# A change to a kernel

A Trainium2 kernel in raw Bass. Each change is traced through the code before it is run; then its result is given, and at the end why.

## The inputs

From the reference program:

~~~python
D_MODEL = 1024
BATCH = 1
SEQ = 512
DEPTH = 2
MEM_LEN = 256
ROPE_THETA = 10000.0
EPS = 1e-6
Q_BLOCK = 128
MAX_POS_OFFSET = 4096
DIFF_HEADS = 8
DIFF_HEAD_DIM = 64
DIFF_V_DIM = 2 * DIFF_HEAD_DIM
DIFF_QK_W = DIFF_HEADS * 2 * DIFF_HEAD_DIM
DIFF_V_W = DIFF_HEADS * DIFF_V_DIM
MLA_HEADS = 8
MLA_Q_LORA = 384
MLA_KV_LORA = 256
MLA_NOPE_DIM = 64
MLA_ROPE_DIM = 32
MLA_V_DIM = 64
MLA_QK_DIM = MLA_NOPE_DIM + MLA_ROPE_DIM
MLA_V_W = MLA_HEADS * MLA_V_DIM
CROSS_HEADS = 4
CROSS_HEAD_DIM = 128
CROSS_W = CROSS_HEADS * CROSS_HEAD_DIM
N_BRANCHES = 3
D_FF = 4 * D_MODEL
IN_SIZES = (DIFF_QK_W, DIFF_QK_W, DIFF_V_W, MLA_Q_LORA, MLA_KV_LORA + MLA_ROPE_DIM, CROSS_W, N_BRANCHES * D_MODEL)
IN_WIDTH = sum(IN_SIZES)
D_MIX = D_MODEL
W_GROUP = D_MIX // 4
HEAD_DIM = 64
ROT_DIM = HEAD_DIM // 4
ROPE_THETA_2 = 500000.0
DSA_HEADS = W_GROUP // HEAD_DIM
IDX_HEADS = 8
IDX_DIM = 32
IDX_ROT = IDX_DIM // 4
DSA_TOPK = 256
NSA_HEADS = W_GROUP // HEAD_DIM
CMP_LEN = 32
def setup_inputs(seed=0):
    out = dict(first_inputs(seed))
    for name, value in second_inputs(seed + 1).items():
        if name != "x":
            out[name + "_2"] = value
    return out
def setup_inputs(seed=0):
    import zlib
    import numpy as np
    out = dict(_drawn_inputs(seed))
    spreads = {}
    factors = {'g_mix': 4.753,
     'b_gate': 8.0,
     'diff_q_gain': 8.0,
     'diff_k_gain': 7.863,
     'diff_lambda': 3.702,
     'diff_out_gain': 7.744,
     'mla_qa_gain': 8.0,
     'mla_kva_gain': 8.0,
     'mla_q_gain': 8.0,
     'mla_k_gain': 8.0,
     'mem_gain': 8.0,
     'cross_q_gain': 8.0,
     'cross_k_gain': 8.0,
     'g_mlp': 2.876,
     'pe_cmp_2': 64.0,
     'norm_w_2': 4.89,
     'w_cmp_k_2': 8.0,
     'w_cmp_v_2': 3.893,
     'pool_scale_2': 8.0}
    for name, (base, spread) in spreads.items():
        noise = np.random.default_rng([zlib.crc32(name.encode()), seed]).standard_normal(out[name].shape)
        drawn = base * np.exp(spread * noise) if base else spread * noise
        out[name] = __import__('jax').numpy.asarray(drawn.astype(out[name].dtype))
    for name, factor in factors.items():
        out[name] = (out[name] * factor).astype(out[name].dtype)
    return out
~~~

## The kernel

This version passes the check below. Parts that the changes do not touch are left out, as marked.

~~~python
from contextlib import ExitStack
import math
import numpy as np
import concourse.bass as bass
from concourse import mybir
F32 = mybir.dt.float32
BF16 = mybir.dt.bfloat16
F32R = mybir.dt.float32r
I32 = mybir.dt.int32
ALU = mybir.AluOpType
ACT = mybir.ActivationFunctionType
AX = mybir.AxisListType
P = 128
SEQ, D, DEPTH, MEM = 512, 1024, 2, 256
TT = SEQ // P
KC = D // P
W512 = 512
EPS = 1e-6
NEG = -1e30
MARK = -3e38
DH, DHD = 8, 64
# ... lines 22 to 28 left out
NCMP, CLEN, CSTR = 31, 32, 16
# ... lines 30 to 42 left out
class Order:
    def __init__(self, groups):
        self.groups = groups
        self.names = list(groups)
        hosts = [n for n in self.names if "inside" not in groups[n] and "beside" not in groups[n]]
        self.half = {n: k % 2 for k, n in enumerate(hosts)}
        self.half |= {n: self.half[groups[n]["beside"]] for n in self.names if "beside" in groups[n]}
        self.half |= {n: 1 - self.half[groups[n]["inside"]] for n in self.names if n not in self.half}
    def index(self, name):
        return self.names.index(name)
    def emptied(self, name):
        upto = self.names[:self.index(name) + 1]
        return (sum(self.groups[n]["by"] == "act" for n in upto),
                sum(self.groups[n]["by"] == "dve" for n in upto))
def program(nc, io, out):
    ctx = ExitStack()
    with ctx:
        def sb(name, shape, dt=F32):
            return ctx.enter_context(nc.sbuf_tensor(name, shape, dt))
        def sem(name):
            return ctx.enter_context(nc.semaphore(name))
# ... lines 64 to 71 left out
            "parts": sb("weight_parts", [P, PARTS, 2, W512], F32R),
            "zero": sb("zero", [P, 1]),
            "warm": sb("warm", [P, 1]),
            "x_squares": sb("x_squares", [P, 3, TT]),
            "probs": sb("probs", [P, 3, 2, W512]),
            "probs_t": sb("probs_key_major", [P, 2, 2, W512]),
            "ident": sb("ident", [P, P]),
            "ident16": sb("ident16", [P, P], BF16),
            "causal16": sb("causal16", [P, P], BF16),
            "causal": sb("causal", [P, P]),
            "cmp16": sb("cmp_mask16", [P, TT, NCMP], BF16),
            "rope": sb("rope_tables", [P, TT, 96]),
            "small": sb("small", [P, 2128]),
# ... lines 85 to 89 left out
        for name, where, at, chunks, width in (("memt", "outs_at", 4096, KC, MEM), ("ot", "arena_at", 0, 16, SEQ),
                                               ("ut", "arena_at", 0, 16, SEQ), ("latt", "outs_at", 0, 5, SEQ),
                                               ("mrg", "outs_at", 0, KC, SEQ)):
            m[name] = [nc.alloc_sbuf_tensor_at(f"{name}_{part}", [P, chunks, width], F32R,
# ... lines 94 to 103 stand in the diff
            signals[n]["slab_landed"] = [sem(f"slab_landed{i}_{n}") for i in range(SLOTS)]
        layer_sems = range(signals[0]["slab_high"].num, signals[-1]["slab_landed"][-1].num + 1)
        run_layers(nc, block_one, io, m, signals)
        nc.gpsimd.sem_clear(layer_sems)
        nc.all_engine_barrier()
        run_layers(nc, block_two, io, m, signals)
def run_layers(nc, make, io, m, signals):
# ... lines 111 to 113 left out
    with nc.Block() as block:
        @block.sync
        def _(sp):
            for part in layers:
                part.program["sync"](sp)
        @block.gpsimd
        def _(pool):
            for part in layers:
                part.program["gpsimd"](pool)
        @block.tensor
        def _(pe):
            for part in layers:
                part.program["tensor"](pe)
        @block.scalar
        def _(act):
            for part in layers:
                part.program["scalar"](act)
        @block.vector
# ... lines 132 to 208 stand in the diff
    "high_written",
    "banks_full",
    "act_emptied", "dve_emptied",
    "mean_squares", "roots",
    "small_loaded",
    "h_normed", "h_normed_act", "row_scaled", "row_squares", "x_added", "tile_full",
# ... lines 215 to 221 stand in the diff
TWO_SEMS = (
    "index_relu", "index_added", "a_ready", "b_ready", "blocks_ready", "cmp_ready", "chosen", "pooled",
    "w_small", "pool_mixed", "gated",
    "gain_landed", "left_gained", "rooted", "row_ready", "left_out", "right_out", "stored",
)
class Programs:
    def __init__(self, layer):
        self.layer, self.program = layer, {}
# ... lines 230 to 239 left out
class Layer:
    def __init__(self, nc, m, s, groups, layer, prev):
        self.nc, self.m, self.s, self.groups, self.layer, self.prev = nc, m, s, groups, layer, prev
        self.order = Order(groups)
        self.slabs = slabs_of(groups)
        self.slab_at = {key: n for n, key in enumerate(self.slabs)}
        self.last = [None, None]
        self.highs = 0
        self.high_by_act = ()
        self.first_wait = {}
    def banks(self, name):
        k = self.order.half[name]
        return self.m["ps"][:, 4 * k + (2 if "beside" in self.groups[name] else 0):4 * k + 4, :]
    def last_before(self, n, of):
        return max(k for k in range(len(self.prev.slabs)) if k % of == n % of)
# ... lines 255 to 262 stand in the diff
                sp.wait_ge(self.prev.s["slab_split"], self.last_before(n, SLOTS) + 1)
            c0, width = g["cols"]
            r0, per = g.get("row0", 0) + k * P, per_slab(g)
            src = g["w"][self.layer:self.layer + 1, r0:r0 + per * P, c0:c0 + width]
            sp.dma_start(self.m["ring"][:, n % SLOTS, 0:per * width].rearrange("p (k n) -> p k n", k=per),
                         src.rearrange("a (k p) n -> p (a k) n", p=P)).then_inc(self.s["slab_landed"][n % SLOTS], 16)
# ... lines 269 to 285 left out
    def split_slabs(self, pool, between=None):
        for n, (name, k) in enumerate(self.slabs):
            if between and (name, k) in between:
                between[name, k]()
            raw, high, low = self.parts_of(n)
            if n not in self.high_by_act:
                self.wait_slab(pool, n)
                self.nc.gpsimd.tensor_tensor(high, raw, self.m["zero"][:].broadcast_to([P, raw.shape[1]]),
                                             ALU.add).then_inc(self.s["slab_high"], 1)
            pool.wait_ge(self.s["slab_high"], n + 1)
            self.nc.gpsimd.tensor_tensor(low, raw, high.bitcast(F32), ALU.subtract).then_inc(self.s["slab_split"], 1)
    def write_slab_highs(self, act, numbers):
        for n in numbers:
            raw, high, _ = self.parts_of(n)
            self.wait_slab(act, n)
            act.wait_ge(self.s["slab_high"], n)
            self.nc.scalar.activation(high, raw, ACT.Copy).then_inc(self.s["slab_high"], 1)
    def emptied(self, eng, name):
        a, d = self.order.emptied(name)
        if a:
            eng.wait_ge(self.s["act_emptied"], a)
        if d:
            eng.wait_ge(self.s["dve_emptied"], d)
    def begin(self, pe, name):
        half = self.order.half[name]
        if "beside" not in self.groups[name]:
            if self.last[half]:
# ... lines 313 to 315 left out
        self.last[half] = name
        if half in self.first_wait:
            pe.wait_ge(*self.first_wait.pop(half))
    def attend(self, pe, A, lo, hi, before_turns=None, projection=None, finished=None, every=1):
# ... lines 320 to 329 left out
        parts = [(0, A.scores), (3, A.turn), (4, A.weight)]
# ... lines 331 to 341 left out
    def project(self, pe, name, act, before=None):
        self.begin(pe, name)
        g, banks, parts = self.groups[name], self.banks(name), self.m["parts"]
        width, chunks, at = g["cols"][1], g["chunks"], g.get("at", 0)
        per = per_slab(g)
        for k in range(0, chunks, per):
            n = self.slab_at[name, k]
            if before and k in before:
                before[k]()
            tiles = g.get("tiles", TT) if g["major"] == "token" else width // P
            if "by_tile" in g and k + per == chunks:
                self.last_slab_by_tile(pe, g, n, k, banks, act).then_inc(self.s["banks_full"], 1)
                break
            for i, (a, b) in enumerate(((0, 0), (1, 0), (0, 1))):
                if i != 1:
                    pe.wait_ge(self.s["slab_split" if b else "slab_high"], n + 1)
                for j in range(per):
                    w, h = parts[:, n % PARTS, b, j * width:(j + 1) * width], act[a][:, at + k + j, :]
                    ends = dict(start=k + j == 0 and i == 0, stop=k + j == chunks - 1 and i == 2)
                    for t in range(tiles):
                        cut = slice(t * P, (t + 1) * P)
                        if g["major"] == "token":
                            last = self.nc.tensor.matmul(banks[:, t, 0:width], h[:, cut], w, **ends)
                        else:
                            last = self.nc.tensor.matmul(banks[:, t, :], w[:, cut], h, **ends)
            last.then_inc(self.s["banks_full" if k + per == chunks else "parts_free"], 1)
# ... lines 368 to 376 left out
    def turn(self, pe, name, tiles, per_bank=W512):
        self.begin(pe, name)
        banks = self.banks(name)
        for bank, col, src in tiles:
# ... lines 381 to 383 left out
                last = self.nc.tensor.transpose(dst, src, self.m["ident"][:])
            else:
                last = self.nc.tensor.matmul(dst, src, self.m["ident"][:], start=True, stop=True)
# ... lines 387 to 405 left out
    def add_left(self, dve, name, junk, scale=None):
        v, x, sq = self.nc.vector, self.m["x"], self.m["x_squares"]
# ... lines 408 to 411 left out
            v.tensor_tensor(x[:, :, 0:W512], self.banks(name), x[:, :, 0:W512], ALU.add).then_inc(self.s["dve_emptied"], 1)
# ... lines 413 to 416 left out
    def add_right(self, dve, name, times, scale=None):
# ... lines 418 to 432 left out
        x, sq = self.m["x"], self.m["x_squares"]
# ... lines 434 to 438 left out
        v, sq = self.nc.vector, self.m["x_squares"]
# ... lines 440 to 456 left out
    def norm_last(self, act, stat, rows, dst):
        act.wait_ge(self.s["row_scaled"], 1)
        t = TT - 1
        self.nc.scalar.activation(dst[:, t, :], rows[:, t, :], ACT.Copy, scale=stat[:, t:t + 1]).then_inc(self.s["h_normed_act"], 1)
# ... lines 461 to 464 left out
    def full(self, eng, name):
        eng.wait_ge(self.s["banks_full"], self.order.index(name) + 1)
    def write_high(self, name, pieces):
        self.full(self.nc.scalar, name)
        for high, low, src, gain in pieces:
            self.nc.scalar.activation(high, src, ACT.Copy, scale=gain).then_inc(self.s["high_written"], 1)
    def write_low(self, name, pieces, per_bank=1):
        for i, (high, low, src, gain) in enumerate(pieces):
            if i % per_bank == 0:
                self.highs += per_bank
                self.nc.vector.wait_ge(self.s["high_written"], self.highs)
            last = self.nc.vector.scalar_tensor_tensor(low, src, gain, high.bitcast(F32), ALU.mult, ALU.subtract)
        last.then_inc(self.s["dve_emptied"], 1)
class Attention:
    def __init__(self, nc, m, s, units):
        self.nc, self.m, self.s, self.units = nc, m, s, units
    def round(self, i, lo, hi, parts, ahead=0):
# ... lines 482 to 491 left out
        return self.m["probs"][:, u % 3, :, 0:32 * a["tiles"]].rearrange("p j (t n) -> p j t n", n=32)[:, :, :, 0:a["width"]]
    def scores_by_tile(self, u):
        pe, a, last = self.nc.tensor, self.units[u], None
# ... lines 495 to 497 left out
        for t in range(a["tiles"]):
# ... lines 499 to 506 left out
        src = self.m["ps"][:, 2 * (u % 2):2 * (u % 2) + 2, 0:32 * a["tiles"]].rearrange("p j (t n) -> p j t n", n=32)[:, :, :, 0:a["width"]]
        out = a["stats"][:, 0]
        v.tensor_reduce(out, src, AX.X, ALU.max, negate=True)
# ... lines 510 to 512 left out
        v.tensor_tensor(self.by_tile(u), src, bc(out, [P, 2, a["tiles"], a["width"]], 3), ALU.add).then_inc(self.s["maxed"], 1)
# ... lines 514 to 525 left out
        v.tensor_tensor(p_, p_, bc(r, [P, 2, a["tiles"], a["width"]], 3), ALU.mult).then_inc(self.s["scaled"], 1)
    def turn_by_tile(self, u):
        pe, a, last = self.nc.tensor, self.units[u], None
# ... lines 529 to 533 left out
            for t in range(a["tiles"]):
# ... lines 535 to 537 left out
        pe, a, last = self.nc.tensor, self.units[u], None
# ... lines 539 to 549 left out
        if "tiles" in a:
# ... lines 551 to 563 left out
        if "tiles" in a:
# ... lines 565 to 591 left out
        if "tiles" in a:
# ... lines 593 to 595 left out
        blocks, rows = max(1, a["n"] // P), min(P, a["n"])
# ... lines 597 to 628 left out
        if "tiles" in a:
# ... lines 630 to 652 left out
        if "tiles" in a:
# ... lines 654 to 657 left out
        last = dve.tensor_reduce(out, self.m["ps"][:, 2 * (u % 2):2 * (u % 2) + 2, 0:a["n"]],
                                 AX.X, ALU.max, negate=True)
        last.then_inc(self.s["maxed"], 1)
    def exp(self, u):
# ... lines 662 to 665 left out
        if "tiles" in a:
            act.activation(self.by_tile(u), self.by_tile(u), ACT.Exp).then_inc(self.s["exped"], 1)
            return
        for j in range(2):
            last = act.activation(self.m["probs"][:, u % 3, j, 0:a["n"]],
                                  self.m["ps"][:, 2 * (u % 2) + j, 0:a["n"]], ACT.Exp,
                                  bias=self.m["negmax"][:, u % 4, j:j + 1],
                                  accum_out=self.m["rowsum"][:, u % 8, j:j + 1])
        last.then_inc(self.s["exped"], 1)
    def copy(self, u):
# ... lines 676 to 679 left out
        rows, width = min(P, a["n"]), max(P, a["n"])
        if "tiles" in a:
            rows, width = a["width"], P * a["tiles"]
        if "joined" in a:
            act.activation(self.m["probs_t"][:, u % 2, 0, 0:width], self.m["ps"][:, 4 + u % 2, 0:width],
                           ACT.Copy).then_inc(self.s["turned_copied"], 1)
            return
        act.activation(self.m["probs_t"][0:rows, u % 2, :, 0:width], self.m["ps"][0:rows, 4:6, 0:width],
                       ACT.Copy).then_inc(self.s["turned_copied"], 1)
def view(buf, at, *shape):
    size = int(np.prod(shape))
    names = "abcd"[:len(shape)]
    flat = buf[:, at:at + size]
    if len(shape) == 1:
        return flat
    return flat.rearrange(f"p ({' '.join(names)}) -> p {' '.join(names)}",
                          **{n: x for n, x in zip(names[1:], shape[1:])})
class Columns:
    def __init__(self, buf):
        self.buf, self.at = buf, 0
    def take(self, *shape):
        got = view(self.buf, self.at, *shape)
        self.at += int(np.prod(shape))
        assert self.at <= self.buf.shape[1], self.at
        return got
# ... lines 705 to 708 left out
def block_one(nc, io, m, s, layer, prev):
    tok = lambda w, c0, width, chunks=KC, by="act", **kw: dict(w=w, cols=(c0, width), chunks=chunks, major="token", by=by, **kw)
    feat = lambda w, c0, chunks=KC, by="act", **kw: dict(w=w, cols=(c0, W512), chunks=chunks, major="feature", by=by, **kw)
    turned, parts = dict(by="act"), dict(by="dve")
    w_in = io["w_in"]
    groups = {
        **({} if layer else {"mem_t": dict(parts, inside="mk")}),
        "h_t0": dict(parts, inside="mk"), "mk": tok(io["w_mem_kv"], 0, W512, tiles=2),
        "h_t1": dict(parts, inside="mv"),
        "mv": tok(io["w_mem_kv"], W512, W512, tiles=2, beside="mk"),
        "xq": tok(w_in, C_XQ, W512),
        "dq0": tok(w_in, 0, W512, by="dve"), "xq_t": dict(turned, inside="dq1"), "mk_t": dict(turned, inside="dq1"),
        "dq1": tok(w_in, W512, W512, by="dve"), "dk0": tok(w_in, 2 * W512, W512, by="dve"), "dk1": tok(w_in, 3 * W512, W512),
        "lat0": tok(w_in, C_LAT, LATW // 2),
        "d_t0": dict(turned, inside="lat1"), "d_t1": dict(turned, inside="lat1"), "d_t2": dict(turned, inside="lat1"),
        "d_t3": dict(turned, inside="lat1"), "lat1": tok(w_in, C_LAT + LATW // 2, LATW // 2),
        "lat_t0": dict(parts, inside="dv0"), "lat_t1": dict(parts, inside="dv0"), "dv0": tok(w_in, C_DV, W512),
# ... lines 726 to 746 left out
    for f in range(2):
# ... lines 748 to 751 left out
        for half in range(2):
            groups[f"down{f}{half}"] = tok(io["w_mlp2"], half * W512, W512, FF // P // 2, by="dve", row0=f * FF // 2,
                                         **(dict(by_tile=True) if f and half else {}))
    L = Layer(nc, m, s, groups, layer, prev)
    full = L.full
    mk0, mv0 = L.slab_at["mk", 0], L.slab_at["mv", 0]
# ... lines 758 to 763 stand in the diff
    dv = view(arena, 16384, TT, D)
    memx = view(m["probs"][:].rearrange("p a b n -> p (a b n)"), 0, 2, D)
    memt, latt, ot, mrg, ut = m["memt"], m["latt"], m["ot"], m["mrg"], m["ut"]
    xq = view(arena, 12288, TT, W512)
    mk = view(arena, 14336, 2, W512)
    hn = view(arena, 16384, TT, D)
    xqt = view(arena, 16384, CH, SEQ)
    mkt = view(arena, 18432, CH, MEM)
    mv = view(arena, 19456, 2, W512)
# ... lines 773 to 784 left out
    sq = view(outs, 0, 4 * W512)
# ... lines 786 to 794 left out
    scratch = tabs.rearrange("p k t g d -> p (k t g d)")
    st_mem, st_h, st_d, st_lat, st_o = c.take(2), c.take(TT), c.take(TT, 32), c.take(TT, 2), c.take(TT, DH)
# ... lines 797 to 824 left out
    A = Attention(nc, m, s, units)
# ... lines 826 to 828 left out
    small = [
# ... lines 830 to 845 left out
    n_small, n_first = 16 * len(small), 1 if layer else 2
    def four(name, dst, at, gains, width=SEQ):
        return [(dst[0][:, at + c, :], dst[1][:, at + c, :], L.banks(name)[:, c, 0:width], gains(at + c)) for c in range(4)]
    col = lambda buf: (lambda k: buf[:, k:k + 1])
    split = {name: [(memt[0][:, c, :], memt[1][:, c, :], L.banks(name)[:, c // 2, (c % 2) * MEM:(c % 2 + 1) * MEM],
# ... lines 851 to 857 left out
    block = Programs(L)
    if True:
        @block.sync
        def _(sp):
# ... lines 862 to 868 stand in the diff
                pool.wait_ge(s["mla_scales"], 1)
                for src, st in ((qm, st_qm), (km, st_km)):
# ... lines 871 to 883 stand in the diff
                pe.wait_ge(s["h_normed_act"], 1)
                L.turn(pe, f"h_t{k}", [(c, t * P, hn[:, t, (4 * k + c) * P:(4 * k + c + 1) * P]) for c in range(4) for t in range(TT)])
            if layer:
# ... lines 887 to 895 stand in the diff
                pe.wait_ge(s["cross_normed"], 1)
                L.turn(pe, "xq_t", [(h, t * P, xq[:, t, h * P:(h + 1) * P]) for h in range(CH) for t in range(TT)])
            def turn_mk():
                L.turn(pe, "mk_t", [(h, t * P, mk[:, t, h * P:(h + 1) * P]) for h in range(CH) for t in range(2)])
# ... lines 900 to 936 left out
            L.project(pe, "wo0", mrg, {4 * k: lambda k=k: pe.wait_ge(s["merged"], k + 1) for k in range(2)})
# ... lines 938 to 942 left out
            def turn_left():
                L.emptied(pe, "wo0")
                turn_x(L.banks("wo0"), 0).then_inc(s["left_turned"], 1)
# ... lines 946 to 949 left out
            for f in range(2):
                for j in range(ups):
                    if f == j == 0:
                        L.project(pe, "up00", ht, {0: lambda: pe.wait_ge(s["left_split"], 1), 2: turn_right,
# ... lines 954 to 961 left out
        def _(act):
            a = nc.scalar
            emptied, root = s["act_emptied"], [0]
            def load_small(which):
                with nc.allow_non_contiguous_dma("vectors of a layer, four bytes each"):
                    for dst, src in which:
                        act.dma_start(dst, src).then_inc(s["small_loaded"], 16)
            load_small(small[:n_first])
            def roots(buf):
                root[0] += 1
                act.wait_ge(s["mean_squares"], root[0])
                a.activation(buf, buf, ACT.Sqrt).then_inc(s["roots"], 1)
            squares = [0]
            def square(name, tiles=TT):
                if squares[0]:
                    act.wait_ge(s["squares_used"], squares[0])
                squares[0] += 1
                a.activation(sq[:, 0:tiles * W512].rearrange("p (t n) -> p t n", t=tiles), L.banks(name)[:, 0:tiles, :],
                             ACT.Square).then_inc(s["squares"], 1)
            def empty(name, dst, tiles=4, width=W512):
                full(act, name)
                a.activation(dst, L.banks(name)[:, 0:tiles, 0:width], ACT.Copy).then_inc(emptied, 1)
            def scaled(name, pieces):
                full(act, name)
# ... lines 986 to 995 stand in the diff
            def high_of(name, pieces):
                full(act, name)
                for k in pieces:
# ... lines 999 to 1017 stand in the diff
            empty("xq", xq)
            roots(st_cross)
            act.wait_ge(s["lam_dots"], 1)
            a.activation(dots, dots, ACT.Exp).then_inc(s["lam_exps"], 1)
            act.wait_ge(s["small_loaded"], n_small)
            def after(g, name, following):
                first = L.slab_at[following, 0] if following else 0
                highs = (lambda a, b: L.write_slab_highs(act, range(first + a, first + b))) if following in led else lambda a, b: None
# ... lines 1026 to 1039 left out
            def square_last():
                act.wait_ge(s["squares_used"], squares[0])
                squares[0] += 1
                a.activation(sq[:, 0:TT * W512].rearrange("p (t n) -> p t n", t=TT), qk[:, :, 3 * W512:],
                             ACT.Square).then_inc(s["squares"], 1)
# ... lines 1045 to 1056 left out
            a.activation(latkv, L.banks("lat1")[:, :, rest:LATW // 2], ACT.Copy).then_inc(emptied, 1)
# ... lines 1058 to 1078 left out
            def round_out(u):
                act.wait_ge(s["weighted"], u + 1)
                h, i = units[u]["pair"], units[u]["i"]
                a.activation(od[:, i, h * P:(h + 1) * P], ps[:, 6 + u % 2, 0:P], ACT.Copy,
                             scale=m["recip"][:, u % 8, 0:1]).then_inc(s["finished"], 1)
# ... lines 1084 to 1116 left out
            for f in range(2):
                if layer == 0 and f == 1:
                    roots(st_mem)
                    act.wait_ge(s["next_gain_loaded"], 16)
                    L.write_high("next_mem_t", split["next_mem_t"])
                for j in range(ups):
                    k = f * ups + j
                    if layer == k == 0:
                        with nc.allow_non_contiguous_dma("gains of the next layer, four bytes each"):
                            act.dma_start(*mem_gain(1)).then_inc(s["next_gain_loaded"], 16)
                    full(act, f"up{f}{j}")
                    if k >= 2:
                        act.wait_ge(s["dve_emptied"], L.order.emptied(f"up{(k - 2) // ups}{(k - 2) % ups}")[1])
# ... lines 1130 to 1134 left out
                    a.activation(ut[0][:, 4 * j:4 * j + 4, :], r, ACT.Copy).then_inc(s["high_written"], 1)
            L.square_right(act, 2, hn)
        @block.vector
        def _(dve):
            v = nc.vector
            norm, used = [0], [0]
            def rstd(buf, sizes):
# ... lines 1142 to 1146 left out
                dve.wait_ge(s["roots"], norm[0])
# ... lines 1148 to 1151 left out
            def head_sums(dst, tiles, heads, width):
                used[0] += 1
                dve.wait_ge(s["squares"], used[0])
                v.tensor_reduce(dst, sq[:, 0:tiles * heads * width].rearrange("p (t h d) -> p t h d", t=tiles, h=heads),
                                AX.X, ALU.add).then_inc(s["squares_used"], 1)
            def scale_mem():
                dve.wait_ge(s["roots"], norm[0])
                v.reciprocal(st_mem, st_mem)
                v.drain()
                for t in range(2):
                    last = v.tensor_scalar(memx[:, t, :], memx[:, t, :], st_mem[:, t:t + 1], None, ALU.mult)
                last.then_inc(s["mem_normed"], 1)
            def mean_mem(src):
# ... lines 1165 to 1181 stand in the diff
            v.drain()
            v.tensor_reduce(dots, lamw, AX.X, ALU.add).then_inc(s["lam_dots"], 1)
            v.tensor_scalar(qkg[:, 0, :], qkg[:, 0, :], DHD ** -0.5, None, ALU.mult)
            v.drain()
# ... lines 1186 to 1199 left out
            dve.wait_ge(s["lam_exps"], 1)
# ... lines 1201 to 1205 left out
            def rope_diff(g, source):
                stat = st_d[:, :, 8 * g:8 * (g + 1)]
                turns = [view(outs, 2048 + 1024 * k, TT, 8, 32) for k in range(2)]
                dst = qk[:, :, W512 * g:W512 * (g + 1)].rearrange("p t (h d) -> p t h d", h=8)
# ... lines 1210 to 1213 left out
                def products():
                    head_sums(stat, TT, 8, DHD)
                    v.drain()
                    v.tensor_scalar(stat, stat, 1.0 / DHD, EPS, ALU.mult, ALU.add).then_inc(s["mean_squares"], 1)
# ... lines 1218 to 1225 left out
                    if g < 3:
                        last.then_inc(s["dve_emptied"], 1)
                    dve.wait_ge(s["roots"], norm[0])
# ... lines 1229 to 1353 left out
                    v.tensor_tensor(merging if b == 0 else gated, L.banks(name), g, ALU.mult).then_inc(s["dve_emptied"], 1)
# ... lines 1355 to 1400 left out
def block_two(nc, io, m, s, layer, prev):
    w_in, x, ht, arena, outs, ps, ident = io["w_in_2"], m["x"], m["ht"], m["arena"], m["outs"], m["ps"], m["ident"]
    tok = lambda w, c0, width, by="act": dict(w=w, cols=(c0, width), chunks=KC, major="token", by=by)
# ... lines 1404 to 1406 left out
    groups = {
        "h_t0": by_dve, "h_t1": by_dve,
        "za0": tok(w_in, 0, A_W // 2), "za1": tok(w_in, A_W // 2, A_W // 2),
        "zb0": tok(w_in, Z_B, B_W // 2),
        "a_t0": dict(turned, inside="zb1"), "a_t1": dict(turned, inside="zb1"), "zb1": tok(w_in, Z_B + B_W // 2, B_W // 2),
        "ix10": dict(turned, inside="ag"), "ix11": dict(turned, inside="ag"), "ag": feat(Z_AGATE, 256),
# ... lines 1413 to 1419 left out
    L = Layer(nc, m, s, groups, layer, prev)
    full = L.full
# ... lines 1422 to 1437 left out
    hn = view(outs, 0, TT, D)
# ... lines 1439 to 1448 left out
    st_h, sg, top8 = c.take(TT), c.take(TT, 12), c.take(8)
    units = []
    rows = (slice(0, 64), slice(64, 128))
    for p2 in range(2):
        gates = sg[:, :, 6 * p2:6 * p2 + 6].rearrange("p i (j k) -> p k j i", j=2)
        shared = dict(pair=p2, bank=6 + p2, room=0, chunk=2 + p2)
        units.append(dict(shared, kind=0, i=0, n=TT * NCMP, tiles=TT, width=NCMP, mask=(m["cmp16"], 0), last=False,
                          q=[qbt[r, p2, :] for r in rows], k=[kcmpt[r, :] for r in rows], v=[vcmp[0:NCMP, 0:HD2]] * 2,
                          gate=gates[:, 0], stats=tile_stats[:, p2]))
        for i in (3, 0, 2, 1):
            n = (i + 1) * P
            q = [qbt[r, p2, i * P:(i + 1) * P] for r in rows]
            causal = (m["causal16"][:], i * P)
# ... lines 1462 to 1474 left out
    A = Attention(nc, m, s, units)
# ... lines 1476 to 1478 left out
    small = [(norm_w, one("norm_w_2").rearrange("a (c p) -> p (a c)", p=P))]
# ... lines 1480 to 1489 left out
    split = [[(ht[0][:, 4 * k + j, :], ht[1][:, 4 * k + j, :], L.banks(f"h_t{k}")[:, j, :], norm_w[:, 4 * k + j:4 * k + j + 1])
              for j in range(4)] for k in range(2)]
    final = layer == DEPTH - 1
    gain, left_mean = view(dup.rearrange("p k t n -> p (k t n)"), 0, D), top8[:, 0:TT]
    y, x_gained = view(arena, TT * D, TT, D), view(arena, 2 * TT * D, TT, W512)
    block = Programs(L)
    if True:
        @block.sync
        def _(sp):
# ... lines 1499 to 1505 stand in the diff
                    sp.wait_ge(s["right_out"], t + 1)
                    sp.dma_start(io["out"][0, t * P:(t + 1) * P, :], y[:, t, :]).then_inc(s["stored"], 16)
                sp.wait_ge(s["stored"], 16 * TT)
        @block.gpsimd
        def _(pool):
# ... lines 1511 to 1553 left out
        def _(pe):
# ... lines 1555 to 1619 left out
            def empty(name, pieces):
                full(act, name)
                for dst, src, func, scale in pieces:
                    last = a.activation(dst, src, func, scale=scale)
                last.then_inc(done, 1)
# ... lines 1625 to 1740 left out
                v.tensor_tensor(work[:, n - P:n], score[:, n - P:n], m["causal"][:], ALU.add)
                v.drain()
                def take():
                    v.max(top8, work[:, 0:n])
                    v.drain()
                    v.match_replace(work[:, 0:n], top8, work[:, 0:n], MARK)
                    v.drain()
# ... lines 1748 to 1802 left out
            v.tensor_scalar(left_mean, m["x_squares"][:, 0, :], 1.0 / D, EPS, ALU.mult, ALU.add)
# ... lines 1804 to 1821 left out
    causal = np.where(np.arange(P)[None, :] <= q[:, None], 0.0, NEG).astype(f)
# ... lines 1823 to 1829 left out
        ang = pos.astype(f)[:, None] * inv[None, :]
        return np.concatenate([np.cos(ang), np.sin(ang)], axis=1).astype(f)
# ... lines 1832 to 1850 left out
    arrays, io = {}, {}
# ... lines 1852 to 1854 left out
        io[name] = nc.dram_tensor(f"in_{name}", a.shape, mybir.dt.from_np(a.dtype), kind="ExternalInput").ap()
# ... lines 1856 to 1859 left out
~~~

## The check

Each version is built for the chip and then run in the instruction-level simulator with its race detector on. The run must end, and the outputs must be finite and agree with the reference within bounds. A version can fail by a data race, a semaphore race, a deadlock, NaN or inf, wrong values, a read of memory that it has not written, or a refusal by the build. The simulator fills memory that was never written with NaN and refuses most reads of bytes that still belong to an earlier tile.

## Change 1, to the kernel above

~~~diff
--- before.py
+++ after.py
@@ -94,10 +94,8 @@
                                                offset=m[where] + 4 * (at + k * chunks * width))
                        for k, part in enumerate(("high", "low"))]
         m["ps"] = ctx.enter_context(nc.psum_tensor("ps", [P, 8, W512], F32))
-        loaded, x_landed, angles, sines = (sem(n) for n in ("inputs_loaded", "x_landed", "angles_ready", "sines_ready"))
         io["out"] = out
-        mem_landed, mem_squared = sem("mem_landed"), sem("mem_squared")
-        prologue(nc, io, m, loaded, x_landed, angles, sines, mem_landed, mem_squared)
+        m["opening"] = Opening(nc, io, m, sem)
         signals = []
         for n in range(DEPTH):
             signals.append({name: sem(f"{name}_{n}") for name in SHARED_SEMS + ONE_SEMS + TWO_SEMS})
@@ -132,77 +130,85 @@
         def _(dve):
             for part in layers:
                 part.program["vector"](dve)
-def prologue(nc, io, m, loaded, x_landed, angles, sines, mem_landed, mem_squared):
-    small, rope = m["small"], m["rope"]
-    pos_i = small[:, 0:TT].bitcast(I32)
-    pos_f = small[:, TT:2 * TT]
-    freq = small[:, 16:64]
-    ang = small[:, 64:256].rearrange("p (t f) -> p t f", t=TT)
-    turns = small[:, 256:448].rearrange("p (t f) -> p t f", t=TT)
-    red = small[:, 448:832].rearrange("p (t f) -> p t f", t=TT)
-    masks = small[:, 832:832 + P + TT * NCMP]
-    C1 = 6.28125
-    C2 = float(np.float32(2 * math.pi - C1))
-    C3 = float(np.float32(2 * math.pi - C1 - C2))
-    MAGIC = 1.5 * 2 ** 23
-    PI = float(np.nextafter(np.float32(math.pi), np.float32(0)))
-    with nc.Block() as block:
-        @block.sync
-        def _(sp):
-            sp.dma_start(m["ident"][:], io["c_ident"]).then_inc(loaded, 16)
-            sp.dma_start(masks, io["c_masks"]).then_inc(loaded, 16)
-            sp.dma_start(freq, io["c_freq"].partition_broadcast(P)).then_inc(loaded, 16)
-            with nc.allow_non_contiguous_dma("positions, four bytes each"):
-                sp.dma_start(pos_i, io["positions"].rearrange("a (t p) -> p (a t)", p=P)).then_inc(loaded, 16)
-            sp.dma_start(view(m["probs"][:].rearrange("p a b n -> p (a b n)"), 0, 2, D),
-                         io["mem"].rearrange("a (t p) d -> p (a t) d", p=P)).then_inc(mem_landed, 16)
-            for t in range(2, TT):
-                sp.dma_start(m["x"][:, t, :], io["x"][0, t * P:(t + 1) * P, :]).then_inc(x_landed, 16)
-        @block.vector
-        def _(dve):
-            v = nc.vector
-            dve.wait_ge(loaded, 4 * 16)
-            v.memset(m["zero"][:], 0.0)
-            v.tensor_copy(m["ident16"][:], m["ident"][:])
-            v.tensor_copy(m["causal"][:], masks[:, 0:P])
-            v.tensor_copy(m["causal16"][:], masks[:, 0:P])
-            v.tensor_copy(m["cmp16"][:], masks[:, P:].rearrange("p (t n) -> p t n", t=TT))
-            v.tensor_copy(pos_f, pos_i)
+class Opening:
+    def __init__(self, nc, io, m, sem):
+        self.nc, self.io, self.m = nc, io, m
+        self.ident_landed, self.mem_landed, self.x_landed, self.consts_landed = (
+            sem(n) for n in ("ident_landed", "mem_landed", "x_landed", "consts_landed"))
+        self.mem_split, self.angles, self.sines = sem("mem_split"), sem("angles_ready"), sem("sines_ready")
+        scratch = Columns(view(m["arena"], 4096, 2048))
+        self.pos_i = scratch.take(TT).bitcast(I32)
+        self.pos_f = scratch.take(TT)
+        self.freq = scratch.take(48)
+        self.ang, self.turns = scratch.take(TT, 48), scratch.take(TT, 48)
+        self.red = scratch.take(TT, 96)
+        self.masks = scratch.take(P + TT * NCMP)
+        self.mem = view(m["probs"][:].rearrange("p a b n -> p (a b n)"), 0, 2, D)
+    def load_first(self, sp):
+        sp.dma_start(self.m["ident"][:], self.io["c_ident"]).then_inc(self.ident_landed, 16)
+        for t in range(2):
+            sp.dma_start(self.mem[:, t, :], self.io["mem"][0, t * P:(t + 1) * P, :]).then_inc(self.mem_landed, 16)
+    def load_rest(self, sp):
+        for t in range(TT):
+            sp.dma_start(self.m["x"][:, t, :], self.io["x"][0, t * P:(t + 1) * P, :]).then_inc(self.x_landed, 16)
+        sp.dma_start(self.masks, self.io["c_masks"]).then_inc(self.consts_landed, 16)
+        sp.dma_start(self.freq, self.io["c_freq"].partition_broadcast(P)).then_inc(self.consts_landed, 16)
+        with self.nc.allow_non_contiguous_dma("positions, four bytes each"):
+            sp.dma_start(self.pos_i, self.io["positions"].rearrange("a (t p) -> p (a t)", p=P)).then_inc(self.consts_landed, 16)
+    def square_x(self, dve):
+        v, m = self.nc.vector, self.m
+        v.memset(m["x_squares"][:, 1, :], 0.0)
+        for t in range(TT):
+            dve.wait_ge(self.x_landed, 16 * (t + 1))
+            rows = m["x"][:, t, :]
+            v.scalar_tensor_tensor(view(m["arena"], t * D, D), rows, 1.0, rows, ALU.mult, ALU.mult,
+                                   accum_out=m["x_squares"][:, 0, t:t + 1])
+        v.drain()
+    def square_mem(self, act):
+        for t in range(2):
+            act.wait_ge(self.mem_landed, 32)
+            last = self.nc.scalar.activation(view(self.m["arena"], 8192 + t * D, D), self.mem[:, t, :], ACT.Square,
+                                             accum_out=self.m["x_squares"][:, 2, t:t + 1])
+        return last
+    def reduce_angles(self, dve):
+        v, m = self.nc.vector, self.m
+        ang, turns, red = self.ang, self.turns, self.red
+        C1 = 6.28125
+        C2 = float(np.float32(2 * math.pi - C1))
+        C3 = float(np.float32(2 * math.pi - C1 - C2))
+        MAGIC = 1.5 * 2 ** 23
+        PI = float(np.nextafter(np.float32(math.pi), np.float32(0)))
+        dve.wait_ge(self.ident_landed, 16)
+        dve.wait_ge(self.consts_landed, 3 * 16)
+        v.tensor_copy(m["ident16"][:], m["ident"][:])
+        v.tensor_copy(m["causal"][:], self.masks[:, 0:P])
+        v.tensor_copy(m["causal16"][:], self.masks[:, 0:P])
+        v.tensor_copy(m["cmp16"][:], self.masks[:, P:].rearrange("p (t n) -> p t n", t=TT))
+        v.tensor_copy(self.pos_f, self.pos_i)
+        v.drain()
+        v.tensor_tensor(ang, self.pos_f.unsqueeze(2).broadcast_to([P, TT, 48]),
+                        self.freq.unsqueeze(1).broadcast_to([P, TT, 48]), ALU.mult)
+        v.drain()
+        for k, shift in ((0, 0.25), (1, 0.0)):
+            r = red[:, :, 48 * k:48 * (k + 1)]
+            v.tensor_scalar(turns, ang, 1 / (2 * math.pi), shift, ALU.mult, ALU.add)
             v.drain()
-            v.tensor_tensor(ang, pos_f.unsqueeze(2).broadcast_to([P, TT, 48]),
-                            freq.unsqueeze(1).broadcast_to([P, TT, 48]), ALU.mult)
+            v.tensor_scalar(turns, turns, MAGIC, None, ALU.add)
             v.drain()
-            for k, shift in ((0, 0.25), (1, 0.0)):
-                r = red[:, :, 48 * k:48 * (k + 1)]
-                v.tensor_scalar(turns, ang, 1 / (2 * math.pi), shift, ALU.mult, ALU.add)
-                v.drain()
-                v.tensor_scalar(turns, turns, MAGIC, None, ALU.add)
-                v.drain()
-                v.tensor_scalar(turns, turns, MAGIC, None, ALU.subtract)
-                v.drain()
-                for i, c in enumerate((C1, C2, C3)):
-                    v.scalar_tensor_tensor(r, turns, -c, ang if i == 0 else r, ALU.mult, ALU.add)
-                    v.drain()
-                if k == 0:
-                    v.tensor_scalar(r, r, math.pi / 2, None, ALU.add)
-                    v.drain()
-                v.tensor_scalar(r, r, PI, -PI, ALU.min, ALU.max)
-                v.drain()
-            v.memset(m["x_squares"][:, 1, :], 0.0).then_inc(angles, 1)
-        @block.scalar
-        def _(act):
-            for t in range(2):
-                act.dma_start(m["x"][:, t, :], io["x"][0, t * P:(t + 1) * P, :]).then_inc(x_landed, 16)
-            act.wait_ge(mem_landed, 16)
-            for t in range(2):
-                nc.scalar.activation(view(m["arena"], 8192 + t * D, D), view(m["probs"][:].rearrange("p a b n -> p (a b n)"), t * D, D),
-                                     ACT.Square, accum_out=m["x_squares"][:, 2, t:t + 1])
-            act.wait_ge(x_landed, 16 * TT)
-            for t in range(TT):
-                nc.scalar.activation(view(m["arena"], t * D, D), m["x"][:, t, :], ACT.Square, accum_out=m["x_squares"][:, 0, t:t + 1])
-            act.wait_ge(angles, 1)
-            nc.scalar.activation(rope[:], red, ACT.Sin)
-            nc.scalar.drain().then_inc(sines, 1)
+            v.tensor_scalar(turns, turns, MAGIC, None, ALU.subtract)
+            v.drain()
+            for i, c in enumerate((C1, C2, C3)):
+                v.scalar_tensor_tensor(r, turns, -c, ang if i == 0 else r, ALU.mult, ALU.add)
+                v.drain()
+            if k == 0:
+                v.tensor_scalar(r, r, math.pi / 2, None, ALU.add)
+                v.drain()
+            last = v.tensor_scalar(r, r, PI, -PI, ALU.min, ALU.max)
+            v.drain()
+        last.then_inc(self.angles, 1)
+    def make_sines(self, act):
+        act.wait_ge(self.angles, 1)
+        self.nc.scalar.activation(self.m["rope"][:], self.red, ACT.Sin).then_inc(self.sines, 1)
 SHARED_SEMS = (
     "slab_high", "slab_split",
     "parts_free",
@@ -215,7 +221,7 @@
     "scores", "maxed", "exped", "scaled", "turned", "turned_copied", "weighted", "finished",
 )
 ONE_SEMS = (
-    "squares", "squares_used", "next_mem_loaded", "next_gain_loaded", "lam_dots", "lam_exps",
+    "mem_squared", "squares", "squares_used", "next_mem_loaded", "next_gain_loaded", "lam_dots", "lam_exps",
     "mem_normed", "cross_normed", "latent_normed", "diff_roped", "mla_roped", "mla_scales",
     "outs_ready", "merging_done", "merged_high", "merged", "left_turned", "left_split",
 )
@@ -255,8 +261,8 @@
     def load_slabs(self, sp, between=None):
         for n, (name, k) in enumerate(self.slabs):
             g = self.groups[name]
-            if between and k == 0 and name in between:
-                between[name]()
+            if between and (name, k) in between:
+                between[name, k]()
             if n >= SLOTS:
                 sp.wait_ge(self.s["slab_split"], n - SLOTS + 1)
             elif self.prev:
@@ -758,6 +764,7 @@
     highs_mem = range(mk0 + 3, mv0 + KC)
     led = ("dq1", "dk0", "dk1")
     L.high_by_act = set(highs_mem) | {L.slab_at[name, 0] + k for name in led for k in range(KC)}
+    start = m["opening"]
     x, ht, arena, outs, ps, ident = m["x"], m["ht"], m["arena"], m["outs"], m["ps"], m["ident"]
     qk = view(arena, 0, TT, 2048)
     qkt = view(arena, 8192, 16, SEQ)
@@ -862,7 +869,11 @@
             def load_next_mem():
                 sp.wait_ge(s["merged"], 2)
                 sp.dma_start(memx, io["mem"].rearrange("a (t p) d -> p (a t) d", p=P)).then_inc(s["next_mem_loaded"], 16)
-            L.load_slabs(sp, {} if layer else {"up01": load_next_mem})
+            if layer:
+                L.load_slabs(sp)
+            else:
+                start.load_first(sp)
+                L.load_slabs(sp, {("mk", 2): lambda: start.load_rest(sp), ("up01", 0): load_next_mem})
         @block.gpsimd
         def _(pool):
             def scale_mla():
@@ -871,13 +882,20 @@
                     for t in range(TT):
                         nc.gpsimd.tensor_tensor(src[:, t], src[:, t], bc(st[:, t, :], [P, MH, MQK], 2),
                                                 ALU.mult).then_inc(s["mla_roped"], 1)
+            if not layer:
+                nc.gpsimd.memset(m["zero"][:], 0.0)
+                nc.gpsimd.drain()
             L.split_slabs(pool, {("gate00", 0): scale_mla})
         @block.tensor
         def _(pe):
             def when_emptied(first, second):
                 return {0: lambda: L.emptied(pe, first), 4: lambda: L.emptied(pe, second)}
             def turn_mem(name):
-                pe.wait_ge(s["mem_normed"], 2 if name == "next_mem_t" else 1)
+                if name == "next_mem_t":
+                    pe.wait_ge(s["mem_normed"], 2)
+                else:
+                    pe.wait_ge(start.ident_landed, 16)
+                    pe.wait_ge(start.mem_landed, 2 * 16)
                 L.turn(pe, name, [(c // 2, (c % 2) * MEM + t * P, memx[:, t, c * P:(c + 1) * P]) for c in range(KC) for t in range(2)])
             def turn_h(k):
                 pe.wait_ge(s["h_normed"], TT - 1)
@@ -887,9 +905,12 @@
                 prev.emptied(pe, "next_mem_t")
             else:
                 turn_mem("mem_t")
-                L.emptied(pe, "mem_t")
-            L.project(pe, "mk", memt, {7: lambda: turn_h(0)})
-            L.project(pe, "mv", memt, {5: lambda: turn_h(1)})
+            if layer:
+                L.project(pe, "mk", memt, {7: lambda: turn_h(0)})
+                L.project(pe, "mv", memt, {5: lambda: turn_h(1)})
+            else:
+                L.project(pe, "mk", memt, {k: lambda k=k: pe.wait_ge(start.mem_split, k + 1) for k in range(KC)})
+                L.project(pe, "mv", memt, {2: lambda: turn_h(0), 6: lambda: turn_h(1)})
             L.project(pe, "xq", ht, when_emptied("h_t0", "h_t1"))
             L.project(pe, "dq0", ht)
             def turn_xq():
@@ -986,10 +1007,9 @@
                 for dst, bank, rows, width, gain in pieces:
                     last = a.activation(dst, L.banks(name)[0:rows, bank, 0:width], ACT.Copy, scale=gain)
                 last.then_inc(emptied, 1)
-            if not layer:
-                roots(st_mem)
-            roots(st_h)
-            L.norm_last(act, st_h, x, hn)
+            if layer:
+                roots(st_h)
+                L.norm_last(act, st_h, x, hn)
             act.wait_ge(s["small_loaded"], n_first * 16)
             if not layer:
                 L.write_high("mem_t", split["mem_t"])
@@ -999,19 +1019,45 @@
                     high, low, src, gain = split[name][k]
                     a.activation(high, src, ACT.Copy, scale=gain).then_inc(s["high_written"], 1)
             L.write_slab_highs(act, range(mk0 + 3, mv0))
-            for k in range(4):
-                L.write_slab_highs(act, [mv0 + k])
-                high_of("h_t0", [k])
-            L.write_slab_highs(act, [mv0 + 4])
-            L.write_slab_highs(act, [mv0 + 5, mv0 + 6])
-            high_of("h_t1", [0])
-            L.write_slab_highs(act, [mv0 + 7])
-            high_of("h_t1", [1, 2, 3])
-            full(act, "mk")
-            square("mk", 2)
-            empty("mk", mk, 2)
-            full(act, "mv")
-            empty("mv", mv, 2)
+            if layer:
+                for k in range(4):
+                    L.write_slab_highs(act, [mv0 + k])
+                    high_of("h_t0", [k])
+                L.write_slab_highs(act, [mv0 + 4])
+                L.write_slab_highs(act, [mv0 + 5, mv0 + 6])
+                high_of("h_t1", [0])
+                L.write_slab_highs(act, [mv0 + 7])
+                high_of("h_t1", [1, 2, 3])
+                full(act, "mk")
+                square("mk", 2)
+                empty("mk", mk, 2)
+                full(act, "mv")
+                empty("mv", mv, 2)
+            else:
+                L.write_slab_highs(act, [mv0])
+                roots(st_h)
+                L.norm_last(act, st_h, x, hn)
+                L.write_slab_highs(act, [mv0 + 1, mv0 + 2])
+                for k in range(4):
+                    L.write_slab_highs(act, [mv0 + 3 + k])
+                    high_of("h_t0", [k])
+                L.write_slab_highs(act, [mv0 + 7])
+                high_of("h_t1", range(4))
+                start.square_mem(act).then_inc(s["mem_squared"], 1)
+                roots(st_mem)
+                act.wait_ge(s["mem_normed"], 1)
+                full(act, "mk")
+                squares[0] += 1
+                for t in range(2):
+                    last = a.activation(sq[:, t * W512:(t + 1) * W512], L.banks("mk")[:, t, :], ACT.Square,
+                                        scale=st_mem[:, t:t + 1])
+                last.then_inc(s["squares"], 1)
+                for name, dst in (("mk", mk), ("mv", mv)):
+                    full(act, name)
+                    for t in range(2):
+                        last = a.activation(dst[:, t, :], L.banks(name)[:, t, :], ACT.Copy, scale=st_mem[:, t:t + 1])
+                    last.then_inc(emptied, 1)
+                start.make_sines(act)
             load_small(small[n_first:])
             full(act, "xq")
             square("xq")
@@ -1165,17 +1211,28 @@
                 v.tensor_scalar(st_mem, src, 1.0 / D, EPS, ALU.mult, ALU.add).then_inc(s["mean_squares"], 1)
                 norm[0] += 1
             if not layer:
-                mean_mem(m["x_squares"][:, 2, 0:2])
+                dve.wait_ge(s["small_loaded"], n_first * 16)
+                for k, (high, low, src, gain) in enumerate(split["mem_t"]):
+                    if k % 2 == 0:
+                        L.highs += 2
+                        dve.wait_ge(s["high_written"], L.highs)
+                    v.scalar_tensor_tensor(low, src, gain, high.bitcast(F32), ALU.mult, ALU.subtract).then_inc(start.mem_split, 1)
+                v.drain().then_inc(s["dve_emptied"], 1)
+                start.square_x(dve)
             L.row_scales(dve, st_h)
-            if not layer:
-                scale_mem()
             norm[0] += 1
             L.norm_first(dve, st_h, norm[0], x, hn)
             dve.wait_ge(s["small_loaded"], n_first * 16)
-            if not layer:
-                L.write_low("mem_t", split["mem_t"], per_bank=2)
             for name in ("h_t0", "h_t1"):
                 L.write_low(name, split[name])
+            if not layer:
+                dve.wait_ge(s["mem_squared"], 1)
+                mean_mem(m["x_squares"][:, 2, 0:2])
+                dve.wait_ge(s["roots"], norm[0])
+                v.reciprocal(st_mem, st_mem)
+                v.drain().then_inc(s["mem_normed"], 1)
+                start.reduce_angles(dve)
+                dve.wait_ge(start.sines, 1)
             dve.wait_ge(s["small_loaded"], n_small)
             v.tensor_tensor(lamw[:, 0, :], lamv[:, 0, :], lamv[:, 1, :], ALU.mult)
             v.tensor_tensor(lamw[:, 1, :], lamv[:, 2, :], lamv[:, 3, :], ALU.mult)
@@ -1499,7 +1556,7 @@
             def load_gain():
                 L.emptied(sp, "b_t0")
                 sp.dma_start(gain, io["final_norm_w_2"].partition_broadcast(P)).then_inc(s["gain_landed"], 16)
-            L.load_slabs(sp, {"wo0": load_gain} if final else {})
+            L.load_slabs(sp, {("wo0", 0): load_gain} if final else {})
             if final:
                 for t in range(TT):
                     sp.wait_ge(s["left_out"], t + 1)
~~~

### Trace

1. The hunks in diff order:
 - Setup: `prologue(...)` and its semaphores go; `Opening(nc, io, m, sem)` comes.
 - `Opening`: `ident_landed`, `mem_landed`, `x_landed`, `consts_landed`, `mem_split`, `angles`, `sines`; scratch in arena 4096..6144; methods for SP, DVE and ACT.
 - `ONE_SEMS`: `mem_squared` added. `load_slabs`: `between` keyed by `(name, k)`.
 - SP of block one: `load_first`, then slabs, with `load_rest` before slab `("mk", 2)`.
 - Pool: memset of `zero`, then a drain. PE: `turn_mem` waits on DMA; `mk` waits `mem_split`; in layer 0 `turn_h(0)` and `turn_h(1)` both move into `mv`.
 - ACT: layer 0 gets its own order; `mk` and `mv` are scaled by `st_mem`. DVE: split of raw memory, `square_x`, later `mean_mem` and `reduce_angles`.
 - Block two: key `("wo0", 0)`.

2. Removed block. The prologue was a whole `nc.Block` ahead of the layers; its streams now run inside layer 0's block, so each consumer must be ordered after its producer there. `ident`: PE waits `ident_landed` 16, the only increment on it. `zero`: the Pool writes it, drains, and the Pool reads it in `split_slabs`. `rope`: DVE waits `start.sines` 1 before the later work. These shown readers are covered; readers in left-out lines cannot be judged.

3. Scratch. `Columns` takes 4+4+48+192+192+384+252 = 1076 of 2048 elements from arena 4096. `square_x` writes 0..4095 and `square_mem` writes 8192..10239. `hn` starts at 16384. No overlap among these; `qk` over 0..8191 belongs to later work, and DVE waits for `sines` before going on.

4. Memory loads. Two DMAs raise `mem_landed`, and both readers wait for 32, the full total. `consts_landed` has three DMAs and one wait of 48, again the total. Both waits need every increment, so no mixture can satisfy them early.

5. The x loads. SP issues four DMAs with no wait between them:
 `for t in range(TT): sp.dma_start(self.m["x"][:, t, :], ...).then_inc(self.x_landed, 16)`.
 DVE reads with
 `dve.wait_ge(self.x_landed, 16 * (t + 1))`, then `rows = m["x"][:, t, :]`.
 Trip t=0 waits for 16, t=1 for 32, t=2 for 48, t=3 for 64. Only 64 is the total. Can 16 come from something other than DMA 0? The Trainium skill's DMA page says that each engine posts its own +1, that completion is not FIFO per issuing engine, and that when two DMAs in flight share a semaphore a wait of 16·(k+1) can pass before DMA k has landed. Here 10 increments of DMA 0 and 6 of DMA 1 make 16 while part of `x[:, 0, :]` is still old. The old prologue waited only for `16 * TT`. Nothing else orders the first three reads: DVE's earlier waits concern memory and small vectors. This is a wait that different increments can meet.

6. `zero`-side and slab order. `load_rest` runs before slab 2 is loaded and itself waits for nothing, so SP cannot block there. `("up01", 0)` replaces `"up01"` with `k == 0`; the meaning is unchanged, and so is `("wo0", 0)`.

7. `mem_t` and `mk`. DVE increments `mem_split` once per chunk after the low write, and PE waits k+1 before chunk k, so 1..8 for eight chunks. Highs come before: DVE waits `high_written` 2, 4, 6, 8. The increments have one producer in order. `v.drain().then_inc(dve_emptied)` gives the group its count 1. This closes.

8. `norm` and `roots` counts. DVE: `row_scales` is first (norm 1), `mean_mem` second (norm 2). ACT: `roots(st_h)` is 1, `roots(st_mem)` is 2, `roots(st_cross)` is 3. The orders match. `mem_normed` becomes 1 here and, through `scale_mem`, 2 for the next memory, as `turn_mem` expects.

9. Moving `turn_h(0)`. The `groups` dict is untouched: `mem_t`, `h_t0`, `mk`, `h_t1`, `mv`. `full` waits `banks_full` for `self.order.index(name) + 1`, so `h_t0` needs 2 and `mk` needs 3. In layer 0 PE now finishes in the order `mem_t` (1), `mk` (2), `h_t0` (3), `h_t1` (4), `mv` (5). Does `high_of("h_t0", [0])` still wait for the transposes? Its wait for 2 is met by the last matmul of `mk`, while PE has still to run `mv` chunks 0 and 1 before `{2: lambda: turn_h(0)}`.

10. Is ACT held by something else? Ahead of that read it writes highs for `mv0+1`, `mv0+2`, `mv0+3`, slabs 9, 10, 11. `wait_slab` is left out; a wait for a freed slot would name slab 11 − PARTS, and with two or more slots that is slab 9 or earlier, which PE finishes before the transposes. Whether ACT can read the banks of `h_t0` unordered against PE's writes, while they still hold `mem_t`, turns on `wait_slab`. The stale `banks_full` indexes are a second fault. `h_t1` (4) and `mv` (5) still match; `mk` (3) does not.

11. Deadlock in the new order. PE at `mv` chunk 2 needs `h_normed_act`, which ACT gives after slab 8's high and `roots(st_h)`; that needs `square_x`, which follows the memory lows. PE has already been given the eight `mk` highs. `turn_h(1)` at chunk 6 needs `h_t0` emptied, for which ACT writes highs through slab 14; slabs through 13 are freed by then. No cycle shows in the printed lines.

12. `mk` scaling. `ACT.Square` with `scale=st_mem[:, t:t+1]` and `ACT.Copy` with the same scale follow `mem_normed` 1, raised by a drain after the reciprocal. ACT may read PSUM and take a per-partition scale. The algebra is a row scale moved past the product, so values stand.

13. Weighing. Two faults stand: the intermediate waits on `x_landed` (step 5) and the stale `banks_full` indexes of `h_t0` and `mk` (steps 9 and 10). DVE's wait for 16 comes first: ACT reaches `h_t0` only after `roots(st_h)`, which depends on `square_x`. The shared count is ambiguous on every schedule. The forecast is a semaphore race on `x_landed`, with the stale `banks_full` indexes as the next most likely cause of a report.

Verdict before the run: it fails with a semaphore race (chance of passing: 4 in 100).

### Result

The version failed with a semaphore race.

~~~text
SemaphoreRace: DVE (I-17773) waits for semaphore $102 x_landed >= 16, which can be met by SP (I-67) (incremented it to 16) and also by SP (I-70) (incremented it to 64): on hardware the wait may pass after either.
~~~

## Trying a fix

Step 5 found it: DVE I-17773 is trip t=0's wait for 16 on `x_landed`; I-67 and I-70 are SP's first and last x loads. Each tile needs its own semaphore. Steps 9 and 10's stale `h_t0` index is mended too, keeping `emptied` counts in group order.

~~~diff
--- before.py
+++ after.py
@@ -44,5 +44,5 @@
     def __init__(self, groups):
         self.groups = groups
-        self.names = list(groups)
+        self.names, self.filled = list(groups), list(groups)
         hosts = [n for n in self.names if "inside" not in groups[n] and "beside" not in groups[n]]
         self.half = {n: k % 2 for k, n in enumerate(hosts)}
@@ -50,7 +50,7 @@
         self.half |= {n: 1 - self.half[groups[n]["inside"]] for n in self.names if n not in self.half}
     def index(self, name):
-        return self.names.index(name)
+        return self.filled.index(name)
     def emptied(self, name):
-        upto = self.names[:self.index(name) + 1]
+        upto = self.names[:self.names.index(name) + 1]
         return (sum(self.groups[n]["by"] == "act" for n in upto),
                 sum(self.groups[n]["by"] == "dve" for n in upto))
@@ -134,6 +134,7 @@
     def __init__(self, nc, io, m, sem):
         self.nc, self.io, self.m = nc, io, m
-        self.ident_landed, self.mem_landed, self.x_landed, self.consts_landed = (
-            sem(n) for n in ("ident_landed", "mem_landed", "x_landed", "consts_landed"))
+        self.ident_landed, self.mem_landed, self.consts_landed = (
+            sem(n) for n in ("ident_landed", "mem_landed", "consts_landed"))
+        self.x_landed = [sem(f"x_landed{t}") for t in range(TT)]
         self.mem_split, self.angles, self.sines = sem("mem_split"), sem("angles_ready"), sem("sines_ready")
         scratch = Columns(view(m["arena"], 4096, 2048))
@@ -151,5 +152,5 @@
     def load_rest(self, sp):
         for t in range(TT):
-            sp.dma_start(self.m["x"][:, t, :], self.io["x"][0, t * P:(t + 1) * P, :]).then_inc(self.x_landed, 16)
+            sp.dma_start(self.m["x"][:, t, :], self.io["x"][0, t * P:(t + 1) * P, :]).then_inc(self.x_landed[t], 16)
         sp.dma_start(self.masks, self.io["c_masks"]).then_inc(self.consts_landed, 16)
         sp.dma_start(self.freq, self.io["c_freq"].partition_broadcast(P)).then_inc(self.consts_landed, 16)
@@ -160,5 +161,5 @@
         v.memset(m["x_squares"][:, 1, :], 0.0)
         for t in range(TT):
-            dve.wait_ge(self.x_landed, 16 * (t + 1))
+            dve.wait_ge(self.x_landed[t], 16)
             rows = m["x"][:, t, :]
             v.scalar_tensor_tensor(view(m["arena"], t * D, D), rows, 1.0, rows, ALU.mult, ALU.mult,
@@ -761,4 +762,6 @@
     L = Layer(nc, m, s, groups, layer, prev)
     full = L.full
+    if not layer:
+        L.order.filled[1:3] = ["mk", "h_t0"]
     mk0, mv0 = L.slab_at["mk", 0], L.slab_at["mv", 0]
     highs_mem = range(mk0 + 3, mv0 + KC)
~~~

Each x wait now counts the single DMA of its own tile, so no other load can meet it. In layer 0 `full` asks 2 for `mk` and 3 for `h_t0`, the order in which PE fills them; `emptied` still counts by group order. Three more semaphores are a small risk. Left-out uses of `index`, likely in `wait_slab`, and faults that the first report hid are the larger ones. Chance of passing: 77 in 100.

The patched version passed the check.

The run confirms that the patched version passes, though it was not run on a chip. A semaphore per tile cures the reported fault; it keeps the tile-by-tile waits and costs three more semaphores. The `filled` hunks match `h_t0` and `mk` to PE's order, but no run tested them alone, so step 10 stays unproven. That other uses of `index` stand in left-out lines was a guess.

## Why change 1 failed

An increment that a wait did not count is safe when it is ordered after the wait, or after the increments that the wait counted. The later loads in `load_rest` are ordered after neither, so the waits for 32 and 48 had the same fault as the first. The rule for DMAs in flight on one semaphore comes from the Trainium skill's DMA page.

The earlier prologue also shared `x_landed`, but its reader waited once for `16 * TT`, the full total, which protected it.

Results on a chip could be wrong too: the page reports stale reads from this arrangement in one test program on trn2.

The trace in hindsight. The forecast of the trace was right, and step 5 decided it. Step 1 slips in a detail that the diff shows: `turn_h(1)` was already inside `mv`, at chunk 5, and only moves to chunk 6; it is `turn_h(0)` that moves from `mk` into `mv`. The runs do not settle what the stale indexes of steps 9 and 10 do: the failing run reported the semaphore race, and the patched version mended both places at once. Step 10 also leans on `wait_slab`, which is left out. The arithmetic in step 9 holds: in the failing version `h_t0` asks for 2 while PE finishes `mk` second and `h_t0` third.

To carry over. When one wait for the sum of several DMAs is split into a wait per DMA, check that every increment a wait does not count is ordered after that wait or after the increments that it counts. While the DMAs are in flight together, a partial count names no particular transfer.
